# A change to a kernel

A Trainium2 kernel in Tile. Each change is traced through the code before it is run; then its result is given, and at the end why.

## The inputs

From the reference program:

~~~python
D_MODEL = 2048
BATCH = 1
SEQ = 128
DEPTH = 1
DEC_BATCH = 1
DEC_SEQ = 256
PAST_LEN = 128
GRID_W = 64
GLA_HEADS = 4
GLA_DK = 128
GLA_DV = 256
GLA_KEY_WIDTH = GLA_HEADS * GLA_DK
GLA_VAL_WIDTH = GLA_HEADS * GLA_DV
GLA_RANK = 16
GLA_TAU = 16.0
FOURIER_GROUPS = 4
FOURIER_GROUP_DIM = 256
FOURIER_WIDTH = FOURIER_GROUPS * FOURIER_GROUP_DIM
IN_COLS = 2 * GLA_KEY_WIDTH + 2 * GLA_VAL_WIDTH + 2 * GLA_RANK + FOURIER_WIDTH
FFN_HIDDEN = ((8 * D_MODEL + 3 * 256 - 1) // (3 * 256)) * 256
N_MOD = 6
EPS = 1e-6
kernel_name = "hybrid_gla_fnet_diffusion_step"
_drawn_inputs = setup_inputs
def setup_inputs(seed: int = 0) -> dict:
    key = jax.random.key(seed)
    ks = jax.random.split(key, 32)
    f32 = jnp.float32
    nrm = lambda i, shape, s: (jax.random.normal(ks[i], shape, f32) * s)
    gain = lambda i, shape: 1.0 + 0.05 * jax.random.normal(ks[i], shape, f32)
    st_shape = (DEC_BATCH, DEPTH, GLA_HEADS, GLA_DK, GLA_DV)
    return {
        'x_prompt': nrm(0, (BATCH, SEQ, D_MODEL), 1.0),
        'x_sample': nrm(1, (DEC_BATCH, DEC_SEQ, D_MODEL), 1.0),
        'state_gla_fwd': nrm(2, st_shape, 1.0),
        'state_gla_bwd': nrm(3, st_shape, 1.0),
        'c': nrm(4, (DEC_BATCH, D_MODEL), 1.0),
        'c_ctx': nrm(5, (D_MODEL,), 1.0),
        'w_ada': nrm(6, (DEPTH, D_MODEL, N_MOD * D_MODEL), D_MODEL ** -0.5),
        'b_ada': nrm(7, (DEPTH, N_MOD * D_MODEL), 0.02),
        'norm_pre_mix': gain(8, (DEPTH, D_MODEL)),
        'norm_post_mix': gain(9, (DEPTH, D_MODEL)),
        'norm_pre_ffn': gain(10, (DEPTH, D_MODEL)),
        'norm_post_ffn': gain(11, (DEPTH, D_MODEL)),
        'w_in': nrm(12, (DEPTH, D_MODEL, IN_COLS), D_MODEL ** -0.5),
        'w_a2_fwd': nrm(13, (DEPTH, GLA_RANK, GLA_KEY_WIDTH), GLA_RANK ** -0.5),
        'b_a_fwd': nrm(14, (DEPTH, GLA_KEY_WIDTH), 0.1),
        'w_a2_bwd': nrm(15, (DEPTH, GLA_RANK, GLA_KEY_WIDTH), GLA_RANK ** -0.5),
        'b_a_bwd': nrm(16, (DEPTH, GLA_KEY_WIDTH), 0.1),
        'gla_out_norm': gain(17, (DEPTH, GLA_HEADS, GLA_DV)),
        'w_br_gla': nrm(18, (DEPTH, GLA_VAL_WIDTH, D_MODEL), GLA_VAL_WIDTH ** -0.5),
        'w_br_four': nrm(19, (DEPTH, FOURIER_WIDTH, D_MODEL), FOURIER_WIDTH ** -0.5),
        'w_gate': nrm(20, (DEPTH, D_MODEL, 2 * D_MODEL), D_MODEL ** -0.5),
        'b_gate': nrm(21, (DEPTH, 2 * D_MODEL), 0.02),
        'w_out': nrm(22, (DEPTH, D_MODEL, D_MODEL), D_MODEL ** -0.5),
        'w_ffn_gate': nrm(23, (DEPTH, D_MODEL, FFN_HIDDEN), D_MODEL ** -0.5),
        'w_ffn_up': nrm(24, (DEPTH, D_MODEL, FFN_HIDDEN), D_MODEL ** -0.5),
        'w_ffn_down': nrm(25, (DEPTH, FFN_HIDDEN, D_MODEL), FFN_HIDDEN ** -0.5),
    }
def setup_inputs(seed=0):
    import zlib
    import numpy as np
    out = dict(_drawn_inputs(seed))
    spreads = {}
    factors = {'state_gla_fwd': 6.813, 'state_gla_bwd': 6.951, 'gla_out_norm': 3.031, 'b_gate': 8.0}
    for name, (base, spread) in spreads.items():
        noise = np.random.default_rng([zlib.crc32(name.encode()), seed]).standard_normal(out[name].shape)
        drawn = base * np.exp(spread * noise) if base else spread * noise
        out[name] = __import__('jax').numpy.asarray(drawn.astype(out[name].dtype))
    for name, factor in factors.items():
        out[name] = (out[name] * factor).astype(out[name].dtype)
    return out
~~~

## The kernel

This version passes the check below. Parts that the changes do not touch are left out, as marked.

~~~python
import math
from contextlib import ExitStack
import numpy as np
import concourse.bass as bass
import concourse.tile as tile
from concourse import mybir
from concourse._compat import with_exitstack
from concourse.masks import make_identity
F32 = mybir.dt.float32
F32R = mybir.dt.float32r
U32 = mybir.dt.uint32
AF = mybir.ActivationFunctionType
ALU = mybir.AluOpType
PSUM = bass.MemoryType.PSUM
DRAM = bass.MemoryType.DRAM
ENG = mybir.EngineType
P = 128
D = 2048
KT = D // P
TC = 128
TL = 256
T = TC + TL
CH = 64
NH = 4
DK = 128
DV = 256
TAU = 16.0
EPS = 1e-6
FF = 5632
FT = FF // P
FC = 4
NFC = FT // FC
G = 1024
XU = 2
GD = 256
C_TRI = 0
C_MASK = 512
C_SELS = 640
C_SELR = C_SELS + 2
C_SEL32 = C_SELR + 64
C_CR = C_SEL32 + 32
C_CT = C_CR + 129 + 128 + 129
C_LT = C_CT + 2 * TC
NC = C_LT + 2 * 2 * TL
def _constants():
# ... lines 46 to 68 left out
    for base, n in ((C_CT, TC), (C_LT, TL)):
# ... lines 70 to 74 left out
        for k, m in enumerate((np.cos(ang) * sc, np.sin(ang) * sc)):
            c[:, base + k * w : base + (k + 1) * w] = m.reshape(kk, P, n).transpose(1, 0, 2).reshape(P, w)
    return c
@with_exitstack
def tile_step(ctx: ExitStack, tc: tile.TileContext, a, o):
    nc = tc.nc
    PE, ACT, DVE, POOL, SP = nc.tensor, nc.scalar, nc.vector, nc.gpsimd, nc.sync
    ctx.enter_context(nc.allow_non_contiguous_dma(reason="small column loads"))
    const = ctx.enter_context(tc.tile_pool(name="const", bufs=1))
    actp = ctx.enter_context(tc.tile_pool(name="actp", bufs=1))
    wp = ctx.enter_context(tc.tile_pool(name="wp", bufs=4))
    dram = ctx.enter_context(tc.tile_pool(name="dram", bufs=1, space=DRAM))
    cond = const.tile([P, KT, 2], F32, name="cond")
    SP.dma_start(cond, a["cond"])
    spad = const.tile([P, KT, 32], F32, name="spad")
    POOL.memset(spad, 0.0)
    eps_t = const.tile([P, 1], F32, name="eps_t")
    ones = const.tile([P, P], F32, name="ones")
    POOL.memset(eps_t, EPS)
    POOL.memset(ones, 1.0)
    ident = const.tile([P, P], F32, name="ident")
    make_identity(nc, ident)
    cols = const.tile([P, 6, KT], F32, name="cols_b")
    norms = const.tile([P, 4, KT], F32, name="norms")
    bgate = const.tile([P, 32], F32, name="bgate")
    gnorm = const.tile([P, 8], F32, name="gnorm")
    mods = const.tile([P, 6, KT, 2], F32, name="mods")
    bsc1 = const.tile([P, 2, KT], F32, name="bsc1")
    msx = const.tile([P, 3], F32, name="msx")
    sel32 = const.tile([P, 32], F32, name="sel32")
    selr = const.tile([P, 64], F32, name="selr")
    tmp1 = const.tile([P, 1], F32, name="tmp1")
    ctx.enter_context(tc.manual_schedule(engines={ENG.PE, ENG.Activation, ENG.DVE, ENG.Pool}))
    segs = ((0, TC, 0), (TC, T, 1))
    def alloc_A():
        return tuple(actp.tile([P, KT, T], F32R, tag=f"A_{n}", name=f"A_{n}") for n in ("hi", "lo"))
    def alloc_r(t, name):
        return tuple(actp.tile([P, 8, T], F32R, tag=f"{t}_{n}", name=f"{name}_{n}") for n in ("hi", "lo"))
    def halves(t):
        tl = [actp.tile([P, 8, T], F32, tag=f"{t}_{n}", name=f"{t}{n}") for n in ("hi", "lo")]
        return lambda k: tl[k // 8][:, k % 8, :], tl
    def two(w, i):
        return [w[i, 0], w[i, 1]]
    srcs = [a["w_v"][k] for k in range(KT)]
    for i in range(XU, 8):
# ... lines 120 to 124 left out
    LEAD = 7
# ... lines 126 to 133 left out
    HEAD = 3
# ... lines 135 to 141 left out
    def ffn_srcs(kind, c, j):
        if kind == "d":
            return [a["w_d"][c, j]]
        return two(a["w_" + kind], c * FC + j)
    first = [ffn_srcs(*u) for u in ffn_order[:HEAD]]
    srcs += [f[g] for g in range(2) for f in first]
# ... lines 148 to 151 left out
    def load(raw=None):
        src = next(srcs, None)
        if src is not None:
            if raw is None:
                raw = wp.tile([P, G], F32, tag="raw", name="raw", bufs=2)
            SP.dma_start(raw, src)
            raws.append(raw)
    def split(at=None, eng=DVE):
        if raws:
            raw = raws.pop(0)
            hi, lo = (
                p.tile([P, G], F32R, tag=t, name=n, bufs=b)
                for n, (p, t, b) in zip(("whi", "wlo"), at or ((wp, "whi", 4), (wp, "wlo", 4)))
            )
            ACT.copy(hi, raw)
            eng.tensor_sub(lo, raw, hi.bitcast(F32))
            ready.append((hi, lo))
    def push(at=None):
        load()
        split(at)
    def take():
        return ready.pop(0)
    def grab():
        w = take()
        push()
        return w
    def step(side):
        if side is not None:
            next(side, None)
    def gemm(dst, w, x, kts, n=P, n0=0, k0=0, first=True, last=True):
        for k in range(kts):
            for j, (wi, xi) in enumerate(((0, 0), (0, 1), (1, 0))):
                PE.matmul(
                    dst, w[wi][:, k * n + n0 : k * n + n0 + P], x[xi][:, k0 + k, :],
                    start=first and k == 0 and j == 0, stop=last and k == kts - 1 and j == 2,
                )
    def proj(pool, x, dst, side=None):
        p = pool.tile([P, T], F32, tag="mm", name="pmm")
        for g in range(2):
            gemm(p, grab(), x, 8, k0=8 * g, first=g == 0, last=g == 1)
            if g:
                dst(p)
            step(side)
    def paced(gen, rate):
        due = 0.0
        while True:
            due += rate[0]
            while due >= 1.0:
                due -= 1.0
                if next(gen, 1) is not None:
                    return
            yield
    def split_act(hi, lo, src):
        ACT.copy(hi, src)
        DVE.tensor_sub(lo, src, hi.bitcast(F32))
    def tok_sum(dst, *src):
        for t in range(3):
            for n, s in enumerate(src):
                PE.matmul(
                    dst[:, t : t + 1], s[:, t * P : (t + 1) * P], ones[:, 0:1],
                    start=n == 0, stop=n == len(src) - 1,
                )
    def rsqrt(dst, src, scale):
        ACT.activation(dst, src, AF.Sqrt, bias=eps_t[:, 0:1], scale=scale)
        DVE.reciprocal(dst, dst)
    def rows(pool, dst, r, bufs=2):
        dg = pool.tile([P, T], F32, tag="sq", name="diag", bufs=bufs)
        for t in range(3):
            DVE.tensor_scalar_mul(dg[:, t * P : (t + 1) * P], ident, r[:, t : t + 1])
        PE.matmul(dst, ones, dg, start=True, stop=True)
    hT = alloc_A()
    vrow = actp.tile([P, 3, 1024], F32, tag="B_hi", name="vrow")
    psm = ctx.enter_context(tc.tile_pool(name="psm", bufs=3, space=PSUM))
    pss = ctx.enter_context(tc.tile_pool(name="pss", bufs=5, space=PSUM))
    with ExitStack() as s:
        pa = s.enter_context(tc.tile_pool(name="pa", bufs=1))
        pb = s.enter_context(tc.tile_pool(name="pb", bufs=2))
        slabs = {}
        def load_slab(kb):
            slabs[kb] = [pb.tile([P, KT // 2, 256], F32, tag="slab", name="slab", bufs=5) for _ in range(2)]
            for n, sl in enumerate(slabs[kb]):
                SP.dma_start(sl, a["w_ada1"][kb, :, n * (KT // 2) : (n + 1) * (KT // 2), :])
        xraw = {}
        def load_w(kb):
            load()
            xraw[kb] = pb.tile([P, XU * P], F32, tag="xraw", name="xraw", bufs=2)
            SP.dma_start(xraw[kb], a["w_x"][kb])
        def split_w(kb):
            split()
            hi, lo = (wp.tile([P, G], F32R, tag=n, name=n, bufs=4) for n in ("whi", "wlo"))
            hi, lo = hi[:, 0 : XU * P], lo[:, 0 : XU * P]
            raw = xraw.pop(kb)
            ACT.copy(hi, raw)
            DVE.tensor_sub(lo, raw, hi.bitcast(F32))
            return take(), (hi, lo)
        xn, xnt = halves("C")
        for q in range(4):
# ... lines 249 to 253 left out
        cst = pa.tile([P, 2], F32, name="cstA")
# ... lines 255 to 259 left out
        wlr = pa.tile([P, KT, 32], F32, name="wlr")
# ... lines 261 to 265 left out
        scr = actp.tile([P, 8, T], F32, tag="B_lo", name="scr")
        pv = [psm.tile([P, 512], F32, tag="mm", name="pv") for _ in range(3)]
        pv += [pss.tile([P, 512], F32, tag="side", name="pv") for _ in range(3)]
        pgm = pss.tile([P, 512], F32, tag="side", name="pgm")
        pgv, pmod = pgm[:, 0:256], pgm[:, 256:272]
        px = pss.tile([P, T], F32, tag="side", name="px")
        def gemv(kb, ks=range(KT)):
            slab = slabs[kb]
            for k in ks:
                q = 32 * (k % 4)
                PE.matmul(
                    pgv[q : q + 32, :], spad[:, k, :], slab[k // (KT // 2)][:, k % (KT // 2), :],
                    start=k < 4, stop=k >= KT - 4,
                )
        def passes(w):
            return ((0, w[0]), (0, w[1]), (1, w[0]))
        def vprod(kb, w, parts, ts=range(3)):
            js = passes(w)
# ... lines 284 to 288 left out
            for j, t, g in order:
                x_, w_ = js[j]
                PE.matmul(
                    pv[2 * t + g], hT[x_][:, kb, t * P : (t + 1) * P], w_[:, g * 512 : (g + 1) * 512],
                    start=kb == 0 and j == 0, stop=kb == KT - 1 and j == 2,
                )
        xacc = [pa.tile([P, T], F32, name=f"xacc{u}") for u in range(XU)]
        lracc = pa.tile([P, T], F32, name="lracc")
        def flush(acc, first, dst=None):
            if first:
                DVE.tensor_copy(acc, px)
            else:
                DVE.tensor_add(dst if dst is not None else acc, acc, px)
        def xprod(u, kb, w):
            def mm():
                for j, (x_, w_) in enumerate(passes(w)):
                    PE.matmul(px, w_[:, u * P : (u + 1) * P], hT[x_][:, kb, :], start=j == 0, stop=j == 2)
            return mm, lambda dst=None: flush(xacc[u], kb == 0, dst)
        def lrprod(kb):
            def mm():
                for q in range(4):
                    PE.matmul(
                        px[32 * q : 32 * q + 32, :], wlr[:, kb + q, :], scr[:, (kb + q) % 8, :], start=True, stop=True,
                    )
            return mm, lambda dst=None: flush(lracc, kb == 0, dst)
        ACT.activation(spad[:, :, 0:2], cond, AF.Silu)
        ACT.activation(tmp1, eps_t, AF.Sqrt)
        qs = [pa.tile([P, T], F32, name=f"qsA{n}") for n in range(2)]
        for k in range(KT):
            sq = qs[k] if k < 2 else scr[:, 4 + k % 4, :]
            ACT.activation(sq, xn(k), AF.Square)
            if k >= 2:
                DVE.tensor_add(qs[k % 2], qs[k % 2], sq)
        DVE.tensor_scalar_add(bsc1[:, 0, :], cols[:, 1, :], 1.0)
        DVE.tensor_scalar_add(bsc1[:, 1, :], cols[:, 4, :], 1.0)
        for _ in range(10):
            PE.matmul(px, ones, spad.rearrange("p a b -> p (a b)")[:, 0:T], start=True, stop=True)
        tok_sum(pmod[:, 8:11], *qs)
        gemv(0, range(KT // 2))
        DVE.tensor_scalar_mul(msx, pmod[:, 8:11], 1.0 / D)
        r0 = pa.tile([P, 3], F32, name="r0")
        rsqrt(r0, msx, 1.0)
        rows(pb, px, r0, 1)
        rstd = pa.tile([P, T], F32, name="rstdA")
        ACT.copy(rstd, px)
        prev = None
        for kb in range(KT):
            if kb and kb + 1 < KT:
                load_slab(kb + 1)
                load_w(kb + 1)
            gemv(kb, range(0 if kb else KT // 2, KT))
            todo = []
            if kb and kb % 4 == 0:
                todo.append(lrprod(kb - 4))
            if kb:
# ... lines 344 to 346 left out
            def pe_x(n):
                if todo[n]:
                    todo[n][0]()
# ... lines 350 to 354 left out
            ev = pb.tile([P, 256], F32, tag="ev", name="ev")
# ... lines 356 to 365 left out
            DVE.tensor_scalar(
                mods[:, 1, kb, :], pm[:, 2:4], bsc1[:, 0, kb : kb + 1], norms[:, 0, kb : kb + 1],
                op0=ALU.add, op1=ALU.mult,
            )
            DVE.tensor_scalar_add(mods[:, 0, kb, :], pm[:, 0:2], cols[:, 0, kb : kb + 1])
            for lo, hi, c in segs:
                DVE.tensor_scalar(
                    hf[:, lo:hi], hf[:, lo:hi], mods[:, 1, kb, c : c + 1], mods[:, 0, kb, c : c + 1],
                    op0=ALU.mult, op1=ALU.add,
                )
            flushes[1]()
# ... lines 377 to 387 left out
        cgt = actp.tile([P, 8, T], F32, tag="C_lo", name="cg")
# ... lines 389 to 395 left out
        qk = actp.tile([P, 8, T], F32, tag="B_lo", name="qk")
# ... lines 397 to 406 left out
    adap = ctx.enter_context(tc.tile_pool(name="adap", bufs=1))
    def ada_rest(todo):
        for m in todo:
            for half in range(2):
                acc = adap.tile([P, 2, 1024], F32, tag="adacc", name="adacc")
                for k in range(KT):
                    w = adap.tile([P, 1024], F32, tag="adaw", name="adaw", bufs=2)
                    SP.dma_start(w, a["w_ada"][m - 2, half, k])
                    for c in range(2):
                        if k == 0:
                            DVE.tensor_scalar_mul(acc[:, c, :], w, spad[:, k, c : c + 1])
                        else:
                            DVE.scalar_tensor_tensor(
                                acc[:, c, :], w, spad[:, k, c : c + 1], acc[:, c, :], op0=ALU.mult, op1=ALU.add,
                            )
                    yield
                yield
                pr = pss.tile([P, 256], F32, tag="side", name="pr")
                for c in range(2):
                    for j in range(4):
                        PE.matmul(
                            pr[32 * j : 32 * j + 32, :], selr[:, 32 * c : 32 * c + 32],
                            acc[:, c, j * 256 : (j + 1) * 256], start=c == 0, stop=c == 1,
                        )
                ev = adap.tile([P, 256], F32, tag="adev", name="adev")
                ACT.copy(ev, pr)
                yield
                pt = pss.tile([P, 2, P], F32, tag="side", name="ptm")
# ... lines 435 to 445 left out
    gates_d = dram.tile([32, P, T], F32, name="gates_d")
    qT, kT = qk[:, 0:4, :], qk[:, 4:8, :]
    on = actp.tile([P, 3, 1024], F32, tag="C_hi", name="on")
# ... lines 449 to 452 left out
    with ExitStack() as s:
        pg = s.enter_context(tc.tile_pool(name="pg", bufs=1))
        tri = pg.tile([P, 512], F32R, name="tri")
        mask = pg.tile([P, 2, CH], U32, name="mask")
        ss = pg.tile([P, 3, 4], F32, name="ss")
        def hf(c):
            return slice(64 * (c % 2), 64 * (c % 2) + 64)
        def chunks(x):
            return x.rearrange("p (t c i) -> p t c i", t=3, c=2)
        def gla():
            for h in range(NH):
                kr = pss.tile([P, 3, P], F32, tag="side", name="kr")
                for t in range(3):
                    PE.transpose(kr[:, t, :], kT[:, h, t * P : (t + 1) * P], ident)
                krs = pg.tile([P, 3, P], F32, tag="krs", name="krs")
                ACT.copy(krs, kr)
                att = pg.tile([P, 3, P], F32, tag="att", name="att")
                POOL.memset(att, 0.0)
                s0 = []
                for d in range(2):
                    s0.append(pg.tile([P, DV], F32, tag=f"s0{d}", name="s0"))
# ... lines 474 to 477 left out
                for d in range(2):
                    z = pss.tile([P, 3, P], F32, tag="side", name="z")
# ... lines 480 to 484 left out
                    la = pg.tile([P, 3, P], F32, tag=f"la{d}", name="la")
# ... lines 486 to 489 left out
                    lah = pg.tile([P, 3, P], F32R, tag=f"lah{d}", name="lah")
                    lal = pg.tile([P, 3, P], F32R, tag=f"lal{d}", name="lal")
# ... lines 492 to 495 left out
                for d in range(2):
                    lah, lal = lasplit[d]
                    bT = pss.tile([P, T], F32, tag="side", name="bT")
# ... lines 499 to 504 left out
                    sx = pss.tile([P, 2, P], F32, tag="side", name="sx")
# ... lines 506 to 509 left out
                    eb = pg.tile([P, T], F32, tag=f"eb{d}", name="eb")
                    ACT.activation(eb, bT, AF.Exp)
                    ki = pg.tile([P, T], F32, tag=f"ki{d}", name="ki")
                    ACT.activation(ki, bT, AF.Exp, scale=-1.0)
                    ko = pg.tile([P, 2, P], F32, tag=f"ko{d}", name="ko")
                    ACT.activation(ko, sx, AF.Exp)
                    qi = pg.tile([P, T], F32, tag=f"qi{d}", name="qi")
                    DVE.scalar_tensor_tensor(qi, eb, DK**-0.5, qT[:, h, :], op0=ALU.mult, op1=ALU.mult)
                    DVE.tensor_mul(ki, ki, kT[:, h, :])
                    DVE.tensor_mul(ko, ko, krs[:, 0 : 2 + d : 1 + d, :])
                    last = 0 if d else CH - 1
                    tot = chunks(eb)[:, :, d, last : last + 1]
                    kc = pg.tile([P, 3, CH], F32, tag=f"kc{d}", name="kc")
                    DVE.tensor_mul(kc, chunks(ki)[:, :, d, :], tot.to_broadcast([P, 3, CH]))
                    dc = pg.tile([P, 1], F32, tag=f"dc{d}", name="dc")
                    c = 5 if d else 2
                    e0, e1 = c * CH + last, (c + 1 - 2 * d) * CH + last
                    DVE.tensor_mul(dc, eb[:, e0 : e0 + 1], eb[:, e1 : e1 + 1])
                    qin.append(qi)
# ... lines 529 to 533 left out
                for d in range(2):
                    qi, ki = qin[d], kin[d]
                    at = pss.tile([P, 3, CH], F32, tag="side", name="at")
# ... lines 537 to 545 left out
                    else:
                        am = pg.tile([P, 3, CH], F32, tag="am", name="am")
# ... lines 548 to 553 left out
                cr = pss.tile([P, 3, CH], F32, tag="side", name="cr")
# ... lines 555 to 566 left out
                S = {}
                for d in range(2):
                    for n in range(2):
                        t = n * (1 + d)
                        dl = pss.tile([P, DV], F32, tag="side", name="dl")
                        PE.matmul(dl, kout[d][:, n, :], vrow[:, t, h * DV : (h + 1) * DV], start=True, stop=True)
                        new = pg.tile([P, DV], F32, tag=f"S{d}{n}", name="S")
# ... lines 574 to 576 left out
                        else:
                            DVE.scalar_tensor_tensor(
                                new, s0[d], dec[d][1][:, 0:1], dl, op0=ALU.mult, op1=ALU.add,
                            )
                            S[d] = new
                    yield
                for t in range(3):
                    po = pss.tile([P, DV], F32, tag="side", name="po")
                    ts = slice(t * P, (t + 1) * P)
                    PE.matmul(po, att[:, t, :], vrow[:, t, h * DV : (h + 1) * DV], start=True, stop=t == 0)
                    if t:
                        for d in range(2):
                            PE.matmul(po, qin[d][:, ts], (s0 if t == 1 + d else S)[d], start=False, stop=d == 1)
                    ACT.copy(on[:, t, h * DV : (h + 1) * DV], po)
                    junk = pg.tile([P, DV], F32, tag="junk", name="junk")
                    ACT.activation(junk, po, AF.Square, accum_out=ss[:, t, h : h + 1])
                    yield
            rs = pg.tile([P, 3, 4], F32, name="rs")
            ACT.activation(rs, ss, AF.Sqrt, bias=eps_t[:, 0:1], scale=1.0 / DV)
            DVE.reciprocal(rs, rs)
            for t in range(3):
                for h in range(NH):
                    z = on[:, t, h * DV : (h + 1) * DV]
                    DVE.tensor_scalar_mul(z, z, rs[:, t, h : h + 1])
                yield
        def keep(t, i):
            return lambda p: ACT.copy(t[:, i, :], p)
        for i in range(XU, 4):
            proj(psm, hT, keep(qT, i), ada)
        plr = pss.tile([P, T], F32, tag="side", name="plr")
        PE.matmul(plr[0:32, :], sel32, cgt[:, 6, :], start=True, stop=True)
        lr = cgt[0:33, 7, :]
        ACT.copy(lr[0:32, :], plr[0:32, :])
        POOL.memset(lr[32:33, :], 1.0)
        for i in range(4):
            proj(psm, hT, keep(kT, i), ada)
        DVE.tensor_copy(tri, cg[:, 0:512])
        DVE.tensor_copy(mask, cg[:, C_MASK : C_MASK + 2 * CH].rearrange("p (a b) -> p a b", a=2))
        gl = gla()
        def side():
            while True:
                next(gl, None)
                next(ada, None)
                yield
        sd = side()
        rate[0] = 0.8
        for i in range(32):
            def gate(p, i=i):
                g = pg.tile([P, T], F32, tag="gz", name="gz", bufs=2)
                ACT.activation(g, p, AF.Identity, bias=bgate[:, i : i + 1])
                SP.dma_start(gates_d[i], g)
            proj(psm, hT, gate, sd)
        for _ in gl:
            pass
        oT = alloc_r("B", "o")
        rate[0] = 0.8
        for i in range(8):
            def gcol(p, i=i):
                pt = pss.tile([P, T], F32, tag="side", name="pt")
                for t in range(3):
                    PE.transpose(pt[:, t * P : (t + 1) * P], on[:, t, i * P : (i + 1) * P], ident)
                g = pg.tile([P, T], F32, tag="eb0", name="gs")
                ACT.activation(g, p, AF.Silu)
                og = pg.tile([P, T], F32, tag="eb1", name="og")
                DVE.scalar_tensor_tensor(og, g, gnorm[:, i : i + 1], pt, op0=ALU.mult, op1=ALU.mult)
                split_act(oT[0][:, i, :], oT[1][:, i, :], og)
            proj(psm, hT, gcol, ada)
    fT = alloc_r("C", "f")
    with ExitStack() as s:
        pc = s.enter_context(tc.tile_pool(name="pc", bufs=1))
        b0 = C_CR
        cd = pc.tile([P, NC - b0], F32, name="cd")
        SP.dma_start(cd, a["consts"][:, b0:NC])
        fs = {}
        nyq = pc.tile([P, 3, 4, 32], F32, name="nyq")
        POOL.memset(nyq, 0.0)
        done, fo_a = [0], []
        def dft():
            xcs = {}
            def left(dst, stat, m, q0=None):
                for lat, base, n in ((0, C_CT - b0, TC), (1, C_LT - b0, TL)):
                    kk = n // P
                    for k in range(kk):
                        c0 = base + m * kk * n + k * n
                        PE.matmul(
                            dst[:, TC * lat : TC * lat + n], stat(lat + k), cd[:, c0 : c0 + n],
                            start=k == 0, stop=k == kk - 1,
                        )
            for g in range(4):
                while done[0] < 2 * g + 2:
                    yield
                yield
                xc = pc.tile([P, 3, 2, 2, P], F32, tag="xc", name="xc")
                for t in range(3):
                    px = pss.tile([P, 257], F32, tag="side", name="px")
                    ts = slice(t * P, (t + 1) * P)
                    e, d = fs[g][:, 0, ts], fs[g][:, 1, ts]
                    PE.matmul(px[:, 129:257], d, cd[:, 129:257], start=True, stop=True)
                    PE.matmul(px[:, 0:129], e, cd[:, 0:129], start=True, stop=False)
                    PE.matmul(
                        px[:, 0:129], fs[g][0:1, 1, ts], cd[0:1, 257:386], start=False, stop=True,
                    )
                    for m, c0 in enumerate((0, 129)):
                        ACT.copy(xc[:, t, m], px[:, c0 : c0 + P].unsqueeze(1).to_broadcast([P, 2, P]))
                    ACT.copy(nyq[:, t, g, 0:1], px[:, 128:129])
                yield
                off = (P - 32 * g) % P
                pp = pss.tile([P, T], F32, tag="side", name="pp")
                pq = pss.tile([P, T], F32, tag="side", name="pq")
                rot = xc.rearrange("p t m r c -> p t m (r c)")
                left(pp, lambda k: rot[:, k, 0, off : off + P], 0)
                left(pq, lambda k: rot[:, k, 1, off : off + P], 1)
                sq = pc.tile([P, T], F32, tag="fsin", name="fsin")
                ACT.copy(sq, pq)
                for i, op in ((0, DVE.tensor_sub), (1, DVE.tensor_add)):
                    f = pc.tile([P, T], F32, tag=f"ft{i}", name="ft")
                    op(f, pp, sq)
                    split_act(fT[0][:, 2 * g + i, :], fT[1][:, 2 * g + i, :], f)
                yield
            pn = pss.tile([P, T], F32, tag="side", name="pn")
            for lat, base, n in ((0, C_CT - b0, TC), (1, C_LT - b0, TL)):
                kk = n // P
                for k in range(kk):
                    for g in range(4):
                        PE.matmul(
                            pn[32 * g : 32 * g + 32, TC * lat : TC * lat + n], nyq[:, lat + k, g, :],
                            cd[:, base + k * n : base + (k + 1) * n], start=k == 0, stop=k == kk - 1,
                        )
            for g in range(4):
                r = slice(32 * g, 32 * g + 1)
                split_act(fT[0][r, 2 * g + 1, :], fT[1][r, 2 * g + 1, :], pn[r, :])
            yield
        df = dft()
        def side():
            while True:
                next(df, None)
                next(ada, None)
                yield
        sd = side()
        for i in range(8):
            def fo(p, i=i):
                if i % 2 == 0:
                    fo_a.append(pc.tile([P, T], F32, tag="fa", name="fa"))
                    ACT.copy(fo_a[-1], p)
                else:
                    f = fs[i // 2] = pc.tile([P, 2, T], F32, tag="fs", name="fs", bufs=2)
                    DVE.tensor_add(f[:, 0, :], fo_a[-1], p)
                    DVE.tensor_sub(f[:, 1, :], fo_a[-1], p)
                    done[0] = i + 1
            proj(psm, hT, fo, sd)
        gates = {}
        gorder = iter(branch_order)
        def gate_of():
            b = next(gorder, None)
            if b is not None:
                g = pc.tile([P, T], F32, tag="gate", name="gate", bufs=4)
                SP.dma_start(g, gates_d[b[1] + (16 if b[0] == "b" else 0)])
                ACT.activation(g, g, AF.Sigmoid)
                gates[b] = g
        for _ in range(2):
            gate_of()
        rate[0] = 0.4
        mA, late = {}, []
        mT = None
        for n, (b, i) in enumerate(branch_order):
            if n == LEAD:
                for _ in df:
                    pass
                mT = alloc_A()
            gate_of()
            p = psm.tile([P, T], F32, tag="mm", name="pmm")
            gemm(p, grab(), oT if b == "a" else fT, 8)
            g = gates.pop((b, i))
            if b == "a":
                mA[i] = pc.tile([P, T], F32, tag="mA", name="mA", bufs=8)
                DVE.tensor_mul(mA[i], g, p)
            else:
                y = pc.tile([P, T], F32, tag="yb", name="yb", bufs=2)
                DVE.tensor_mul(y, g, p)
                POOL.tensor_add(y, y, mA[i])
                if late:
                    split_act(*late.pop())
                late.append((mT[0][:, i, :], mT[1][:, i, :], y))
            step(sd)
        split_act(*late.pop())
    mg32, _ = halves("B")
    x1, x1t = halves("C")
    with ExitStack() as s:
        pe = s.enter_context(tc.tile_pool(name="pe", bufs=2))
        for q in range(4):
            SP.dma_start(
                x1t[q // 2][:, 4 * (q % 2) : 4 * (q % 2) + 4, :], a["xT"][:, 4 * q : 4 * q + 4, :],
            )
        ACT.activation(tmp1, eps_t, AF.Sqrt)
        qs = [pe.tile([P, T], F32, tag=f"qs{n}", name="qs", bufs=1) for n in range(3)]
        def add_sq(total, src, first):
            sq = total if first else pe.tile([P, T], F32, tag="sq", name="sq")
            ACT.activation(sq, src, AF.Square)
            return None if first else sq
        def wout(p, i):
            sq0 = add_sq(qs[0], p, i == 0)
            for lo, hi, c in segs:
                ACT.mul(mg32(i)[:, lo:hi], p[:, lo:hi], mods[:, 2, i, c : c + 1])
            sq2 = add_sq(qs[2], mg32(i), i == 0)
            if i == 0:
                DVE.tensor_mul(qs[1], mg32(i), x1(i))
            else:
                DVE.tensor_add(qs[0], qs[0], sq0)
                pr = pe.tile([P, T], F32, tag="sg", name="pr")
                DVE.tensor_mul(pr, mg32(i), x1(i))
                DVE.tensor_add(qs[1], qs[1], pr)
                DVE.tensor_add(qs[2], qs[2], sq2)
        rate[0] = 0.4
        spare_h = ((pe, "hid_hi", 2), (pe, "hid_lo", 2))
        for i in range(KT):
            p = psm.tile([P, T], F32, tag="mm", name="pmm")
            for g in range(2):
                w = grab()
                if i == KT - 1 and g:
                    raw2 = adap.tile([P, 2, G], F32, tag="adacc", name="raw2")
                    load(raw2[:, 0, :])
                    load(raw2[:, 1, :])
                    split(spare_h)
                    split(((adap, "adaw", 2), (adap, "adaw", 2)), POOL)
                    load()
                gemm(p, w, mT, 8, k0=8 * g, first=g == 0, last=g == 1)
                if g:
                    wout(p, i)
                step(ada)
            if i == KT - 4:
                for _ in ada_gen:
                    pass
        pst = [pss.tile([P, 8], F32, tag="side", name=f"pst{n}") for n in range(2)]
        tok_sum(pst[0][:, 0:3], qs[0])
        for n in range(2):
            tok_sum(pst[1][:, 4 * n : 4 * n + 3], qs[n + 1])
        r = pe.tile([P, 2, 3], F32, name="r12", bufs=1)
        rsqrt(r[:, 0, :], pst[0][:, 0:3], 1.0 / D)
        rr = pe.tile([P, 2, T], F32, tag="rr", name="rr", bufs=1)
        prow = pss.tile([P, T], F32, tag="side", name="prow")
        rows(pe, prow, r[:, 0, :])
        split(spare_h, POOL)
        u = pe.tile([P, 2, 3], F32, name="u12", bufs=1)
        DVE.scalar_tensor_tensor(u[:, 0, :], pst[1][:, 4:7], 0.5, r[:, 0, :], op0=ALU.mult, op1=ALU.mult)
        DVE.tensor_add(u[:, 0, :], u[:, 0, :], pst[1][:, 0:3])
        DVE.scalar_tensor_tensor(u[:, 1, :], u[:, 0, :], 2.0 / D, r[:, 0, :], op0=ALU.mult, op1=ALU.mult)
        DVE.tensor_add(u[:, 1, :], u[:, 1, :], msx)
        rsqrt(r[:, 1, :], u[:, 1, :], 1.0)
        ACT.copy(rr[:, 0, :], prow)
        prow2 = pss.tile([P, T], F32, tag="side", name="prow2")
        rows(pe, prow2, r[:, 1, :])
        def res_a(k):
            t1 = pe.tile([P, T], F32, tag="t1", name="t1", bufs=3)
            if k == 0:
                DVE.tensor_mul(t1, mg32(k), prow)
            else:
                POOL.tensor_mul(t1, mg32(k), rr[:, 0, :])
            (POOL if k % 3 == 2 else DVE).tensor_add(x1(k), t1, x1(k))
        zs = {}
        def res_b(k):
            z = pe.tile([P, T], F32, tag="hf", name="z", bufs=4)
            if k % 3 == 2 or k == 0:
                r2 = prow2 if k == 0 else rr[:, 1, :]
                for lo, hi, c in segs:
                    DVE.scalar_tensor_tensor(
                        z[:, lo:hi], x1(k)[:, lo:hi], mods[:, 4, k, c : c + 1], r2[:, lo:hi],
                        op0=ALU.mult, op1=ALU.mult,
                    )
                    ACT.activation(h2[0][:, k, lo:hi], z[:, lo:hi], AF.Identity, bias=mods[:, 3, k, c : c + 1])
            else:
                DVE.tensor_mul(z, x1(k), rr[:, 1, :])
                for lo, hi, c in segs:
                    ACT.activation(
                        z[:, lo:hi], z[:, lo:hi], AF.Identity,
                        bias=mods[:, 3, k, c : c + 1], scale=mods[:, 4, k, c : c + 1],
                    )
                ACT.copy(h2[0][:, k, :], z)
            zs[k] = z
        def res_c(k):
            z = zs.pop(k)
            if k % 3 == 2 or k == 0:
                for lo, hi, c in segs:
                    DVE.scalar_tensor_tensor(
                        h2[1][:, k, lo:hi], z[:, lo:hi], mods[:, 3, k, c : c + 1], h2[0][:, k, lo:hi].bitcast(F32),
                        op0=ALU.add, op1=ALU.subtract,
                    )
            else:
                DVE.tensor_sub(h2[1][:, k, :], z, h2[0][:, k, :].bitcast(F32))
        h2 = alloc_A()
        hp = [
            (pss if u == 0 else psm).tile([P, T], F32, tag="mm" if u else "side", name="pmm") for u in range(HEAD)
        ]
        LAG = 2
        for k in range(LAG):
            res_a(k)
        ACT.copy(rr[:, 1, :], prow2)
        for k in range(KT + 1):
            if k < KT:
                res_b(k)
            if k:
                res_c(k - 1)
            if k + LAG < KT:
                res_a(k + LAG)
            if k:
                if k % 8 == 1:
                    hw = [take() for _ in range(HEAD)]
                for n, (j, m) in enumerate(((0, 0), (1, 0), (0, 1))):
                    for u in range(HEAD):
                        PE.matmul(
                            hp[u], hw[u][j][:, ((k - 1) % 8) * P : ((k - 1) % 8 + 1) * P], h2[m][:, k - 1, :],
                            start=k == 1 and n == 0, stop=k == KT and n == 2,
                        )
            if k == 14:
                push()
        for u in range(HEAD - 1):
            push()
        hid, sgs = {}, {}
        acc, _ = None, None
        def gate_dst(p, c, j):
            sgs[j] = pe.tile([P, T], F32, tag="sg", name="sg")
            ACT.activation(sgs[j], p, AF.Silu)
        def up_dst(p, c, j):
            if j == 0:
                hid[c] = tuple(
                    pe.tile([P, FC, T], F32R, tag=f"hid_{n}", name=f"hid_{n}") for n in ("hi", "lo")
                )
            hf = pe.tile([P, T], F32, tag="hf", name="hfE", bufs=4)
            DVE.tensor_mul(hf, sgs.pop(j), p)
            split_act(hid[c][0][:, j, :], hid[c][1][:, j, :], hf)
        dst_of = {"g": gate_dst, "u": up_dst}
        for u in range(HEAD):
            kind, c, j = ffn_order[u]
            dst_of[kind](hp[u], c, j)
        def down(c, i, side):
            w = grab()
            for q in range(2):
                p = pss.tile([P, T], F32, tag="side", name="pdn")
                gemm(p, w, hid[c], FC, n=2 * P, n0=q * P)
                k = 2 * i + q
                if c == 0:
                    ACT.copy(acc(k), p)
                elif c < NFC - 1:
                    DVE.tensor_add(acc(k), acc(k), p)
                else:
                    f = pe.tile([P, T], F32, tag="hf", name="ff", bufs=4)
                    DVE.tensor_add(f, acc(k), p)
                    if late:
                        DVE.tensor_add(qs[0], qs[0], late.pop())
                    if k == KT - 1:
                        sq = pe.tile([P, T], F32, tag="sq", name="sq")
                        DVE.tensor_mul(sq, f, f)
                    else:
                        sq = add_sq(qs[0], f, k == 0)
                    if k:
                        late.append(sq)
                    for lo, hi, cd in segs:
                        ACT.mul(acc(k)[:, lo:hi], f[:, lo:hi], mods[:, 5, k, cd : cd + 1])
            step(side)
        rate[0] = 0.16
        ada = paced(ada_rest((5,)), rate)
        for kind, c, j in ffn_order[HEAD:]:
            if kind == "d":
                if c == 0 and j == 0:
                    acc, _ = halves("B")
                if c == NFC - 1 and j == 0:
                    for _ in ada:
                        pass
                    ACT.activation(tmp1, eps_t, AF.Sqrt)
                    qs[0] = pe.tile([P, T], F32, tag="qs0", name="qsE", bufs=1)
                down(c, j, ada)
            else:
                proj(psm, h2, lambda p: dst_of[kind](p, c, j), ada)
        py = {}
        def put(k, pool, tag):
            py[k] = pool.tile([P, T], F32, tag=tag, name="py")
            PE.matmul(py[k], ident, x1(k), start=True, stop=False)
        for k in (4, 5, 8):
            put(k, psm, "mm")
        pst = pss.tile([P, 4], F32, tag="side", name="pstE")
        tok_sum(pst[:, 0:3], qs[0], late.pop())
        r3 = pe.tile([P, 3], F32, name="r3", bufs=1)
        rsqrt(r3, pst[:, 0:3], 1.0 / D)
        for k in (9, 14, 15):
            put(k, pss, "side")
        prow = pss.tile([P, T], F32, tag="side", name="prowE")
        rows(pe, prow, r3)
        rr = pe.tile([P, T], F32, tag="rr", name="rrE", bufs=1)
        ACT.copy(rr, prow)
        ys = {}
        def scale(k, eng, tag, bufs, r):
            ys[k] = pe.tile([P, T], F32, tag=tag, name="yE", bufs=bufs)
            eng.tensor_mul(ys[k], acc(k), r)
        def finish(k, eng):
            if k in py:
                PE.matmul(py[k], ident, ys[k], start=False, stop=True)
                ACT.copy(x1(k), py[k])
            else:
                eng.tensor_add(x1(k), x1(k), ys[k])
            (ACT if k in py else SP).dma_start(o["yT"][:, k, :], x1(k))
        def step_y(n, k):
            if k in py:
                scale(k, DVE, "sq", 2, rr if n else prow)
                finish(k, DVE)
            elif k in ys:
                finish(k, DVE)
            else:
                scale(k, DVE, "hf", 4, rr)
        s.enter_context(tc.manual_schedule(engines={ENG.PE, ENG.Activation, ENG.DVE, ENG.Pool, ENG.SP}))
        pool_ks = [2, 3, 10, 11]
        for n, k in enumerate((4, 0, 5, 0, 8, 1, 9, 1, 14, 6, 15, 6, 7, 12, 7, 12, 13, 13)):
            if n % 4 == 1 and pool_ks:
                scale(pool_ks[0], POOL, "t1", 3, rr)
            step_y(n, k)
            if n % 4 == 1 and pool_ks:
                finish(pool_ks.pop(0), POOL)
def _tiles(w, n=P):
    k, m = w.shape
    kg = G // n
    return w.reshape(k // (P * kg), kg, P, m // n, n).transpose(3, 0, 2, 1, 4).reshape(m // n, -1, P, G)
def kernel(**inputs):
    import concourse.bacc as _bacc
    import concourse.tile as _tile
    from concourse import mybir as _mybir
    from concourse.bass_utils import run_bass_kernel_spmd as _run
    x = {k: np.asarray(v) for k, v in inputs.items()}
    d = {}
    xx = np.concatenate([x["x_prompt"][0], x["x_sample"][0]], 0)
    d["xT"] = xx.T.reshape(KT, P, T).transpose(1, 0, 2)
    d["cond"] = np.stack([x["c_ctx"], x["c"][0]]).reshape(2, KT, P).transpose(2, 1, 0)
    wa = x["w_ada"][0]
    d["w_ada"] = wa[:, 2 * D :].reshape(KT, P, 4, 2, 1024).transpose(2, 3, 0, 1, 4)
    d["w_ada1"] = wa[:, : 2 * D].reshape(KT, P, 2, KT, P).transpose(3, 1, 0, 2, 4).reshape(KT, P, KT, 2 * P)
    d["b_ada"] = x["b_ada"][0].reshape(6, KT, P).transpose(2, 0, 1)
    d["norms"] = np.stack(
        [x[n][0] for n in ("norm_pre_mix", "norm_post_mix", "norm_pre_ffn", "norm_post_ffn")]
    ).reshape(4, KT, P).transpose(2, 0, 1)
    d["b_gate"] = x["b_gate"][0].reshape(32, P).T
    d["gnorm"] = x["gla_out_norm"][0].reshape(8, P).T
    wi = x["w_in"][0]
    d["w_v"] = wi[:, 1024:2048].reshape(KT, P, 1024)
# ... lines 1017 to 1043 left out
    for n, v in d.items():
        v = np.ascontiguousarray(v)
        arrays[f"in_{n}"] = v
        args[n] = nc.dram_tensor(f"in_{n}", v.shape, _mybir.dt.from_np(v.dtype), kind="ExternalInput").ap()
    for n, shape in (("yT", (P, KT, T)), ("s", (2, NH, DK, DV))):
        outs[n] = nc.dram_tensor(f"out_{n}", shape, F32, kind="ExternalOutput").ap()
# ... lines 1050 to 1052 left out
    y = r["out_yT"].transpose(2, 1, 0).reshape(T, D)
    return (
        np.ascontiguousarray(y[:TC])[None],
        np.ascontiguousarray(y[TC:])[None],
# ... lines 1057 to 1060 left out
~~~

## The check

Each version is built for the chip and then run in the instruction-level simulator with its race detector on. The run must end, and the outputs must be finite and agree with the reference within bounds. A version can fail by a data race, a semaphore race, a deadlock, NaN or inf, wrong values, a read of memory that it has not written, or a refusal by the build. The simulator fills memory that was never written with NaN and refuses most reads of bytes that still belong to an earlier tile. Tile gives a tile its slot at its first write; tiles of one tag take their slots in the order in which the code first writes them, while other ready work may be reordered; a deadlock over slots is found when the kernel is built.

## Change 1, to the kernel above

~~~diff
--- before.py
+++ after.py
@@ -778,6 +778,10 @@
             for lo, hi, c in segs:
                 ACT.mul(mg32(i)[:, lo:hi], p[:, lo:hi], mods[:, 2, i, c : c + 1])
             sq2 = add_sq(qs[2], mg32(i), i == 0)
+            if i == KT - 1:
+                pr = pe.tile([P, T], F32, tag="sg", name="pr")
+                DVE.tensor_mul(pr, mg32(i), x1(i))
+                return sq0, pr, sq2
             if i == 0:
                 DVE.tensor_mul(qs[1], mg32(i), x1(i))
             else:
@@ -800,25 +804,32 @@
                     split(((adap, "adaw", 2), (adap, "adaw", 2)), POOL)
                     load()
                 gemm(p, w, mT, 8, k0=8 * g, first=g == 0, last=g == 1)
+                if i == KT - 1 and g:
+                    part = pss.tile([P, 9], F32, tag="side", name="part")
+                    for n in range(3):
+                        tok_sum(part[:, 3 * n : 3 * n + 3], qs[n])
                 if g:
-                    wout(p, i)
+                    last = wout(p, i)
                 step(ada)
             if i == KT - 4:
                 for _ in ada_gen:
                     pass
         pst = [pss.tile([P, 8], F32, tag="side", name=f"pst{n}") for n in range(2)]
-        tok_sum(pst[0][:, 0:3], qs[0])
-        for n in range(2):
-            tok_sum(pst[1][:, 4 * n : 4 * n + 3], qs[n + 1])
+        for n in range(3):
+            tok_sum(pst[n > 0][:, 3 * (n == 2) : 3 * (n == 2) + 3], last[n])
+        sums = pe.tile([P, 9], F32, name="sums", bufs=1)
+        DVE.tensor_copy(sums, part)
         r = pe.tile([P, 2, 3], F32, name="r12", bufs=1)
-        rsqrt(r[:, 0, :], pst[0][:, 0:3], 1.0 / D)
+        DVE.tensor_add(sums[:, 0:3], sums[:, 0:3], pst[0][:, 0:3])
+        rsqrt(r[:, 0, :], sums[:, 0:3], 1.0 / D)
         rr = pe.tile([P, 2, T], F32, tag="rr", name="rr", bufs=1)
         prow = pss.tile([P, T], F32, tag="side", name="prow")
         rows(pe, prow, r[:, 0, :])
         split(spare_h, POOL)
         u = pe.tile([P, 2, 3], F32, name="u12", bufs=1)
-        DVE.scalar_tensor_tensor(u[:, 0, :], pst[1][:, 4:7], 0.5, r[:, 0, :], op0=ALU.mult, op1=ALU.mult)
-        DVE.tensor_add(u[:, 0, :], u[:, 0, :], pst[1][:, 0:3])
+        DVE.tensor_add(sums[:, 3:9], sums[:, 3:9], pst[1][:, 0:6])
+        DVE.scalar_tensor_tensor(u[:, 0, :], sums[:, 6:9], 0.5, r[:, 0, :], op0=ALU.mult, op1=ALU.mult)
+        DVE.tensor_add(u[:, 0, :], u[:, 0, :], sums[:, 3:6])
         DVE.scalar_tensor_tensor(u[:, 1, :], u[:, 0, :], 2.0 / D, r[:, 0, :], op0=ALU.mult, op1=ALU.mult)
         DVE.tensor_add(u[:, 1, :], u[:, 1, :], msx)
         rsqrt(r[:, 1, :], u[:, 1, :], 1.0)
~~~

### Trace

1. The diff, hunk by hunk.
- Hunk 1, in `wout`: for `i == KT - 1` (15) it writes `pr` (tag "sg", pool `pe`, bufs 2), returns `sq0, pr, sq2`, and skips the three adds into `qs[0..2]`.
- Hunk 2a: at i = 15, g = 1, a new PSUM tile `part` [128, 9] (tag "side", `pss`, 5 slots) takes three `tok_sum` calls over `qs[n]`. `last` holds the return of `wout`.
- Hunk 2b: the `tok_sum` calls into `pst` read `last[n]`, with new columns. A new SBUF tile `sums` [128, 9] gets a copy of `part` plus `pst[0][:, 0:3]`, and `rsqrt` reads it.
- Hunk 3: `sums[:, 3:9]` gains `pst[1][:, 0:6]`, and `u` reads `sums`.
No explicit semaphore is added or removed. Left out: the tail of `ada_rest`, `ffn_order`, and the definition of `ada_gen`.

2. What `qs` holds when `part` is formed. At i = 0, `add_sq(..., True)` writes `qs[0]` and `qs[2]` directly, and `DVE.tensor_mul(qs[1], mg32(i), x1(i))` writes `qs[1]`. At i = 1, 7 and 14 the else branch adds to all three. The `part` sums are traced before `wout(p, 15)`, so they see blocks 0 to 14. Is block 15 lost or counted twice? The early return precedes the adds, so it enters only through `last`, once. `last` is None for i < 15 and is indexed only after the loop.

3. Tag "sq" slots. `pe` has bufs=2. At i = 15, `sq0` and `sq2` fill both slots. Their earlier holders, from i = 14, are released by the DVE adds of i = 14, which wait on nothing later. The next "sq" tile is `dg` in `rows(pe, prow, r[:, 0, :])`, with tag "sq" and bufs=2. Can `dg` wait for ever? It needs `sq0` released. The only reader of `sq0` is `tok_sum(pst[0][:, 0:3], last[0])` on PE, traced before the `rows` matmul and dependent only on the ACT square. The second `dg` needs `sq2` or the first `dg` released, and both have their readers earlier in PE order. No cycle forms.

4. Tag "sg" slots. The new `pr` takes the slot of the i = 13 product, already consumed. PE reads it at n = 1. The next "sg" tile is `sgs[j]` in `gate_dst`, far later. `mg32(15)` is written by the two `ACT.mul` segments, 0:128 and 128:384, before the read, and `x1(15)` still holds the loaded input because `res_a` comes afterwards.

5. Columns. The slice `pst[n > 0][:, 3 * (n == 2) : 3 * (n == 2) + 3]` gives:
- n = 0: `pst[0][:, 0:3]` from `sq0`.
- n = 1: `pst[1][:, 0:3]` from `pr`.
- n = 2: `pst[1][:, 3:6]` from `sq2`.
`part` holds `qs[0]` in 0:3, `qs[1]` in 3:6, `qs[2]` in 6:9. So `sums[:, 3:9] += pst[1][:, 0:6]` pairs `qs[1]` with `pr` and `qs[2]` with `sq2`. The old `u` took `pst[1][:, 4:7]` (the `qs[2]` sum) times 0.5 times r, plus `pst[1][:, 0:3]` (the `qs[1]` sum). The new one takes `sums[:, 6:9]` and `sums[:, 3:6]`, the same quantities. Only the fp32 summation order differs. Every column read has been written: 9 of 9 in `part`, 0:3 in `pst[0]`, 0:6 in `pst[1]`.

6. Written-bits. Each `tok_sum` call here has one source, so each matmul has `start=True, stop=True` and writes one column. The Trainium skill, "PSUM — Partial Sum Buffer", states that a first matmul clears the bits of its bank but not the data. The nine columns of `part` therefore survive each other, since nothing accumulates. Could these starts break the open group in `p`? The `gemm` with `last=g == 1` is traced before them and closes that group, and `p` is a live tile of `psm` in another bank.

7. Tag "side" slots, 5 in all. `for _ in ada_gen: pass` at i = 12 drains the generator that uses "side", and `pn` of the DFT has its readers in the previous phase. First writes then run in this order:
- `part` (1), `pst[0]` (2), `pst[1]` (3), `prow` (4), `prow2` (5), `hp[0]` (6).
Does the sixth block? `part` is released by `DVE.tensor_copy(sums, part)`, and `pst[0]` and `pst[1]` by the two adds into `sums`. All three precede `rsqrt(r[:, 1, :], ...)`, on which `prow2` depends. When `hp[0]` is first written at k = 1, at most `prow` and `prow2` are live. The PSUM total stays 3 + 5 = 8 banks, since the slot size is one bank.

8. Engine order under `manual_schedule`.
- PE: gemm 15, nine `part` matmuls, nine `pst` matmuls, `rows`. The `part` matmuls need the DVE adds of i = 14. On DVE those are traced before the `split` subtractions of i = 15 and depend on no later PE work.
- DVE: `pr`, copy of `part`, add of `pst[0]`, reciprocal, three `dg` writes, add of `pst[1]`, `u`.
- ACT: square, two muls, square, Sqrt. The Sqrt waits on the DVE add, which waits on the PE sum of `sq0`, which waits on the first square.
Every wait points backwards in trace order. The removed adds carried the release of `sq0`, `pr` and `sq2`, and the PE reads now carry it.

9. Bank conflicts. DVE reads `part` while PE may write `pst[0]` or `pst[1]`, and reads `pst[0]` while PE writes `pst[1]`. These are distinct live tiles, each padded to its own bank. `pst[1]` is read only after all six of its columns are traced as written, and Tile orders that read after those writes. ACT no longer reads `pst[0]`.

10. Operand legality. The same skill page allows a VectorE instruction at most one tensor input from PSUM. Each new `tensor_add` has `sums` in SBUF and one `pst` slice, and the copy has only `part`. `u` now reads SBUF alone, all from partition 0. `sq0`, `pr` and `sq2` are F32 SBUF tiles [128, 384], sliced to 128 columns as the stationary operand, which `tok_sum` expects. The in-place adds have identical input and output ranges. No GpSimd instruction touches PSUM.

11. SBUF. `sums` adds 36 bytes per partition, padded. The sum is skipped.

12. Weighing. No step reached a fault. The riskiest new access is the late PE read of `sq0` and `sq2`, which hold both "sq" slots while `dg` needs one. It is closed by the loop `tok_sum(pst[n > 0][...], last[n])` standing before `rows(pe, prow, r[:, 0, :])` and needing only the ACT squares and the DVE product. The remaining risk is SBUF room for `sums`. The version is expected to pass.

Verdict before the run: it passes the check (chance of passing: 90 in 100).

### Result

The version passed the check.

## Why change 1 passed

A near version read memory that it had not written, or went out of bounds:

~~~text
RuntimeError: Attempt to read data for psum tensor part_8554 (id: 221) accessed memory that's potentially conflicting with
  - pr_6201 (line 424, id: 172)
~~~

From that version to this one:

~~~diff
--- before.py
+++ after.py
@@ -806,7 +806,7 @@
                 gemm(p, w, mT, 8, k0=8 * g, first=g == 0, last=g == 1)
                 if i == KT - 1 and g:
-                    part = pss.tile([P, 12], F32, tag="side", name="part")
+                    part = pss.tile([P, 9], F32, tag="side", name="part")
                     for n in range(3):
-                        tok_sum(part[:, 4 * n : 4 * n + 3], qs[n])
+                        tok_sum(part[:, 3 * n : 3 * n + 3], qs[n])
                 if g:
                     last = wout(p, i)
@@ -817,6 +817,6 @@
         pst = [pss.tile([P, 8], F32, tag="side", name=f"pst{n}") for n in range(2)]
         for n in range(3):
-            tok_sum(pst[n > 0][:, 4 * (n == 2) : 4 * (n == 2) + 3], last[n])
-        sums = pe.tile([P, 12], F32, name="sums", bufs=1)
+            tok_sum(pst[n > 0][:, 3 * (n == 2) : 3 * (n == 2) + 3], last[n])
+        sums = pe.tile([P, 9], F32, name="sums", bufs=1)
         DVE.tensor_copy(sums, part)
         r = pe.tile([P, 2, 3], F32, name="r12", bufs=1)
@@ -828,7 +828,7 @@
         split(spare_h, POOL)
         u = pe.tile([P, 2, 3], F32, name="u12", bufs=1)
-        DVE.tensor_add(sums[:, 4:11], sums[:, 4:11], pst[1][:, 0:7])
-        DVE.scalar_tensor_tensor(u[:, 0, :], sums[:, 8:11], 0.5, r[:, 0, :], op0=ALU.mult, op1=ALU.mult)
-        DVE.tensor_add(u[:, 0, :], u[:, 0, :], sums[:, 4:7])
+        DVE.tensor_add(sums[:, 3:9], sums[:, 3:9], pst[1][:, 0:6])
+        DVE.scalar_tensor_tensor(u[:, 0, :], sums[:, 6:9], 0.5, r[:, 0, :], op0=ALU.mult, op1=ALU.mult)
+        DVE.tensor_add(u[:, 0, :], u[:, 0, :], sums[:, 3:6])
         DVE.scalar_tensor_tensor(u[:, 1, :], u[:, 0, :], 2.0 / D, r[:, 0, :], op0=ALU.mult, op1=ALU.mult)
         DVE.tensor_add(u[:, 1, :], u[:, 1, :], msx)
~~~

The place most open to a fault is `DVE.tensor_copy(sums, part)`, which reads the whole tile. `tok_sum` writes one column per matmul, three per call. With `part` shaped `[P, 9]` and the slice `part[:, 3 * n : 3 * n + 3]`, the three calls fill 0:3, 3:6 and 6:9, so all nine columns are written before the copy.

The near version had `[P, 12]` with stride 4. It wrote 0:3, 4:7 and 8:11 and left columns 3, 7 and 11 unwritten. The message names `part_8554` as read and `pr_6201` as the conflict, likely the `pr` of `ada_rest`, an earlier holder of that "side" slot. It does not name the instruction; the copy is the only reader of `part`.

The deciding rule is the check's, shown by the message: most reads of bytes still belonging to an earlier tile are refused, and the read of `part` was one of them.

The near `pst[1][:, 0:7]` also covers unwritten column 3; that refusal is not run. The earlier passing kernel had the same stride of 4, but read only `pst[1][:, 0:3]` and `pst[1][:, 4:7]`. This version reads `pst[1][:, 0:6]`, all written.

The gap columns never reach `u` or `r`, so the near outputs would likely be right on a chip (not run).

The trace in hindsight. The forecast was right. Step 5 decided it by counting written against read columns: 9 of 9 in `part`, 0:3 in `pst[0]`, 0:6 in `pst[1]`. Step 12 ranked the two "sq" slots as the riskiest access, while the near version broke at the column coverage of `part`. Step 7 rested on left-out lines: the definition of `ada_gen` and the tail of `ada_rest`. The pass settles the SBUF room for `sums`, left open in step 11, and the slot orders of steps 3 and 7 for the build. It settles nothing about the chip.

To carry over. When small per-column matmul results in a reused PSUM slot are newly read by one whole-tile copy or one wide slice, list the written columns against the read range. A stride wider than the written group leaves gaps that still belong to the slot's earlier tile.
